# A change to a kernel

A Trainium2 kernel in raw Bass. Each change is traced through the code before it is run; then its result is given, and at the end why.

## The inputs

From the reference program:

~~~python
D_MODEL = 1024
BATCH = 1
SEQ = 1024
DEPTH = 1
DEC_BATCH = 8
DEC_SEQ = 1
PAST_LEN = 4096
PAGE_SIZE = 128
D_CONV = 512
CONV_W = 3
N_HEADS = 8
Q_LORA = 384
KV_LORA = 256
NOPE_DIM = 64
ROPE_DIM = 32
V_DIM = 64
QK_DIM = NOPE_DIM + ROPE_DIM
ROPE_BASE = 10000.0
ATTN_SCALE = QK_DIM ** -0.5
Q_BLOCK = 128
N_GROUPS = 4
EXP_PER_GROUP = 8
N_EXPERTS = N_GROUPS * EXP_PER_GROUP
TOP_K = 2
D_EXPERT = 512
MOE_BLOCK = 128
DN_ALPHA = (2 * DEPTH) ** 0.25
DN_BETA = (8 * DEPTH) ** -0.25
LN_EPS = 1e-5
RMS_EPS = 1e-6
_IN_SPLITS = (D_CONV, 2 * D_CONV, 3 * D_CONV, 3 * D_CONV + Q_LORA,
              3 * D_CONV + Q_LORA + KV_LORA, 3 * D_CONV + Q_LORA + KV_LORA + ROPE_DIM,
              3 * D_CONV + Q_LORA + KV_LORA + ROPE_DIM + D_MODEL)
IN_COLS = 3 * D_CONV + Q_LORA + KV_LORA + ROPE_DIM + 2 * D_MODEL
kernel_name = 'hybrid_conv_mla_hmoe_step'
~~~

The reference program's inputs, by name, type and shape:

~~~text
x_prompt: float32 [1, 1024, 1024]
x_sample: float32 [8, 1, 1024]
cache_ckv: float32 [1, 320, 128, 256]
cache_krope: float32 [1, 320, 128, 32]
state_conv: float32 [1, 8, 2, 512]
page_table: int32 [8, 32]
w_in: float32 [1, 1024, 4256]
conv_w: float32 [1, 3, 512]
q_norm_g: float32 [1, 384]
w_uq: float32 [1, 384, 768]
kv_norm_g: float32 [1, 256]
w_uk: float32 [1, 256, 8, 64]
w_uv: float32 [1, 256, 8, 64]
w_br_conv: float32 [1, 512, 1024]
w_br_attn: float32 [1, 512, 1024]
w_o: float32 [1, 1024, 1024]
ln1_g: float32 [1, 1024]
ln1_b: float32 [1, 1024]
router_w_group: float32 [1, 1024, 4]
router_b_group: float32 [1, 4]
router_w_expert: float32 [1, 1024, 32]
router_b_expert: float32 [1, 32]
w_gate: float32 [1, 32, 1024, 512]
w_up: float32 [1, 32, 1024, 512]
w_down: float32 [1, 32, 512, 1024]
ln2_g: float32 [1, 1024]
ln2_b: float32 [1, 1024]
~~~

## The kernel

This version passes the check below. Parts that the changes do not touch are left out, as marked.

~~~python
from contextlib import ExitStack
import numpy as np
import concourse.bass as bass
from concourse import mybir
F32 = mybir.dt.float32
I32 = mybir.dt.int32
U32 = mybir.dt.uint32
ALU = mybir.AluOpType
ACT = mybir.ActivationFunctionType
AX_X = mybir.AxisListType.X
ds = bass.ds
P = 128
D = 1024
SEQ = 1024
NS = 8
T = SEQ + NS
NT = SEQ // P + 1
KD = D // P
DC = 512
NH = 8
QL_ = 384
CL = 256
NOPE, ROPE, VD = 64, 32, 64
# ... lines 24 to 28 left out
NLD = NPG // RT
PAST = PAGE * NPG
NKG = NPG // 4
NG, EG = 4, 8
NE = NG * EG
FE = 512
ALPHA = 2.0 ** 0.25
# ... lines 36 to 41 stand in the diff
C_Q = 3 * DC
C_KV = C_Q + QL_
C_KR = C_KV + CL
C_GC = C_KR + ROPE
C_GA = C_GC + D
# ... lines 47 to 51 left out
    def link(self, ins):
        self.n += 1
        ins.then_inc(self.sem, 1)
        self.eng.wait_ge(self.sem, self.base + self.n)
# ... lines 56 to 61 left out
def build(nc, a):
    ctx = ExitStack()
    with ctx:
        def sem(name):
            return ctx.enter_context(nc.semaphore(name))
        arena = ctx.enter_context(nc.sbuf_tensor("arena", [P, 53200], F32))
        psum = ctx.enter_context(nc.psum_tensor("psum", [P, 8, 512], F32))
        ctx.enter_context(nc.allow_non_contiguous_dma(reason="small vectors laid out over partitions"))
        def at(off, *shape):
            n = int(np.prod(shape))
            v = arena[:, off:off + n]
# ... lines 73 to 87 left out
        xT = at(Z0, KD, T)
        h_sb = at(Z0, NT, D)
        z = Zone(Z1, Z2)
        sq = z(5, T)
        rs = z(2, T)
        z = Zone(Z2, Z3)
        x_in = [z(D) for _ in range(NT - 1)] + [at(Z3, D)]
        kr_tmp = at(Z3 + D, 2, T)
        z = Zone(Z3, Z4)
        convT = z(4, T)
        oT = z(4, T)
        wring = z(6, KD, P)
        ckv_off = z.o
        ckvT = z(2, T)
        kr_off = z.o
        krT = z(T)
        cq_off = z.o
        cqT = z(3, T)
        cosT = z(T)
        sinT = z(T)
# ... lines 108 to 110 left out
        v_sb = z(SEQ // P, NH, VD)
        gate_st = [z(T), at(free3 + 2 * (CL + ROPE), T)]
        qT = z(2, T)
        z = Zone(Z2, Z3)
        rec_all = at(Z2, 4, SEQ)
        prob = z(2, SEQ)
        probT = z(2, SEQ // P, P)
        kT = z(2, SEQ)
# ... lines 119 to 121 left out
        rope_tmp = ring45.rearrange("p a c -> p (a c)")[:, 0:T]
# ... lines 123 to 133 left out
        z = Zone(Z0 + KD * T, Z1)
# ... lines 135 to 139 left out
        u_sb = z(T + 2)
        acc = z(T)
# ... lines 142 to 154 left out
        gate_in = z(4, T)
        mT = at(Z1, KD, T)
        wo_sb = at(Z2, KD, D)
        z = Zone(HALF_W, Z4)
        xr = z(3, D)
        ln_t = z(2, D)
        ln1g, ln1b = z(D), z(D)
        hT = z(2, KD, P)
        w_r = z(KD, NG + NE)
# ... lines 164 to 172 left out
        sig_x, act_x = act_t[:, 0:CL], sig[:, 0:CL]
        hid = z(2, FE)
        hhT = z(2, 4, P)
        yo = z(2, D)
# ... lines 177 to 183 stand in the diff
        r_cmp = z(NE, NE)
        o_cmp = z(NOVER, NE)
        row_i2, blk_i = z(2, NT), z(2, NT)
        row_f2, blk_f = z(2, NT), z(2, NT)
        fin = h_sb
# ... lines 189 to 191 left out
        ones = z(P)
# ... lines 193 to 213 left out
        self_s = z(NS * NH)
        a_max = z(16)
        a_neg = z(16)
        a_sum = st_nat[:, 0:64]
# ... lines 218 to 230 stand in the diff
        mv = z(2, 2)
        wts, p_sum = z(2, NT), z(NT)
        d_f, slot_of = z(2, NT), z(2, NT)
        tok_i, tok_f = z(NT), z(NT)
        iota_i, iota_f = z(P), z(P)
        blk_tok, w_slot = z(NBLK), z(NBLK)
# ... lines 237 to 241 left out
        pad_row, blk_pad = z(1), z(NBLK)
        blk_at = z(NBLK)
# ... lines 244 to 248 left out
        x_ld = [sem(f"x_ld{i}") for i in range(3)]
# ... lines 250 to 269 left out
        v_done, v_act = sem("v_done"), sem("v_act")
        k_done = sem("k_done")
        chunk_done, chunk_act = sem("chunk_done"), sem("chunk_act")
        q_dve, k_act, k_dve = sem("q_dve"), sem("k_act"), sem("k_dve")
# ... lines 274 to 296 left out
        sg_act = sem("sg_act")
        y_done, yc_dve, ya_dve, m_dve = sem("y_done"), sem("yc_dve"), sem("ya_dve"), sem("m_dve")
        ln1_ld = sem("ln1_ld")
        wo_done, r_dve, var_dve, sd_act = sem("wo_done"), sem("r_dve"), sem("var_dve"), sem("sd_act")
# ... lines 301 to 306 stand in the diff
        ord_dve = sem("ord_dve")
        xg_ld = [sem("xg_ld0"), sem("xg_ld1")]
        te_done, te_act, te_dve = sem("te_done"), sem("te_act"), sem("te_dve")
        g_done, u_done, gs_act, gm_dve, hu_dve = sem("g_done"), sem("u_done"), sem("gs_act"), sem("gm_dve"), sem("hu_dve")
# ... lines 311 to 313 left out
        ow_ld, ox_ld, ov_out = sem("ow_ld"), sem("ox_ld"), sem("ov_out")
        wt_rdy, ws_done, ws_dve = sem("wt_rdy"), sem("ws_done"), sem("ws_dve")
        g_dve, f_dve, f_out, mom_act = sem("g_dve"), sem("f_dve"), sem("f_out"), sem("mom_act")
        f_ld = x_ld + w_ld
        F_BASE = [16 * 2 * (NT // 3)] * 3 + [b + 16 * (KD // 2) for b in GATE_BASE] + [32, 48]
        ah_act, ah_out = sem("ah_act"), [sem("ah_out0"), sem("ah_out1")]
        LAST = [NT - 1] + list(range(NT - 1))
        TILE = LAST
        waste = [xgT[:, 0, :, :].rearrange("p k n -> p (k n)"), xgT[:, 1, :, :].rearrange("p k n -> p (k n)")]
        gates = nc.dram_tensor("gates", (KD, 2, P, T), F32).ap()
        h_rows = nc.dram_tensor("h_rows", (T, D), F32).ap()
        rec_rows = nc.dram_tensor("rec_rows", (NH * (SEQ // P), P), F32).ap()
        sums = nc.dram_tensor("sums", (T + P, D), F32).ap()
        block = ctx.enter_context(nc.Block())
        NQ = SEQ // P
# ... lines 329 to 344 left out
        FIXED, FULL, MID = 2, 10, 20
        kinds = {"f": iter(range(FIXED, FULL)), "m": iter(range(FULL, MID)), "h": iter(range(MID, NE))}
        RANK = [next(kinds["h"])] + list(range(FIXED)) + [next(kinds[c]) for c in "hfmhfmhfmhmhfm" * 2 + "h"]
        assert sorted(RANK) == list(range(NE))
# ... lines 349 to 352 left out
        assert T * NE < FIRST
        def full(n):
            return RANK[n] < FULL
        def three(n):
            return FULL <= RANK[n] < MID
        def room(n):
            return P if full(n) else 3 * P // 4 if three(n) else P // 2
# ... lines 360 to 397 left out
        ABOVE, AT_RANK, MORE = NT + 1, NT + 2, NT + 3
        NPRE, SUM_KV, SUM_Q = 8, 3, 7
        third = lambda v: v.rearrange("p (b n) -> p b n", n=SP3)
        def bset(s, rows=P, lo=0):
            return psum[lo:lo + rows, 3 * s:3 * s + 3, 0:SP3]
        @block.sync
        def _(sp):
            def load_x(t):
                r = rows_of(t)
                if t >= 3:
                    sp.wait_ge(x_ld[t % 3], 16 * (t // 3))
                src = a["x_prompt"][0, t * P:(t + 1) * P, :] if t < NT - 1 else a["x_sample"][:, 0, :]
                sp.dma_start(x_in[t][0:r], src).then_inc(x_ld[t % 3], 16)
# ... lines 411 to 467 left out
            sp.wait_ge(q_dve, NH)
# ... lines 469 to 498 left out
            sp.dma_start(wo_sb, a["w_o"][0].rearrange("(k p) n -> p k n", p=P)).then_inc(wuv_ld, 16)
# ... lines 500 to 507 left out
            def load_residual(n):
                t = TILE[n]
                src = a["x_prompt"][0, t * P:(t + 1) * P, :] if t < NT - 1 else a["x_sample"][:, 0, :]
                sp.dma_start(xr[0:rows_of(t), n % 3, :], src).then_inc(x_ld[n % 3], 16)
# ... lines 512 to 514 left out
            sp.dma_start(ln1g, a["ln1_g"][0].partition_broadcast(P)).then_inc(ln1_ld, 16)
            sp.dma_start(ln1b, a["ln1_b"][0].partition_broadcast(P)).then_inc(ln1_ld, 16)
            sp.dma_start(w_r[:, :, 0:NG], rw("router_w_group")).then_inc(ln1_ld, 16)
            sp.dma_start(w_r[:, :, NG:NG + NE], rw("router_w_expert")).then_inc(ln1_ld, 16)
            sp.dma_start(r_bias[:, 0:NG], a["router_b_group"][0].partition_broadcast(P)).then_inc(ln1_ld, 16)
            sp.dma_start(r_bias[:, NG:NG + NE], a["router_b_expert"][0].partition_broadcast(P)).then_inc(ln1_ld, 16)
# ... lines 521 to 529 left out
            for n, t in enumerate(TILE):
                sp.wait_ge(h_dve, n + 1)
                sp.dma_start(h_rows[t * P:t * P + rows_of(t), :], h_sb[0:rows_of(t), t, :]).then_inc(h_out, 16)
                if n + 3 < NT:
                    load_residual(n + 3)
            sp.wait_ge(lg_done, NT)
            sp.wait_ge(h_dve, NT)
# ... lines 537 to 542 left out
            def expert_at(n):
                return sp.value_load(order[0:1, RANK[n]:RANK[n] + 1].bitcast(I32), min_val=0, max_val=NE - 1)
# ... lines 545 to 547 left out
            sp.wait_ge(ws_dve, 1)
# ... lines 549 to 556 left out
            with sp.If(sp.value_load(ov_on[0:1, 0:1].bitcast(I32), min_val=0, max_val=1)):
                with sp.Fori(0, NOVER) as o:
                    on = sp.value_load(ov_on[0:1, ds(o, 1)].bitcast(I32), min_val=0, max_val=1)
                    with sp.If(on):
                        e = sp.value_load(ov_e[0:1, ds(o, 1)].bitcast(I32), min_val=0, max_val=NE - 1)
# ... lines 562 to 569 left out
            for n, t in enumerate(LAST):
# ... lines 571 to 583 left out
        def _(pool):
            pool.memset(ident, 0.0).then_inc(pool_const, 1)
            pool.memset(ones, 1.0).then_inc(pool_const, 1)
# ... lines 587 to 591 left out
            pool.affine_select(out=ident, in_=ident, compare_op=ALU.not_equal, fill=1.0, base=0,
# ... lines 593 to 606 left out
            pool.dma_start(pt_i.bitcast(I32), a["page_table"].rearrange("b (g q) -> q (b g)", q=RT)).then_inc(idx_i, 16)
            pool.memset(sel, 1.0).then_inc(pool_sel, 1)
            pool.iota(row_i.bitcast(I32), pattern=[[0, 1]], base=0, channel_multiplier=1).then_inc(pool_sel, 1)
# ... lines 610 to 617 left out
            def load_cache(b):
                for g in range(NLD):
                    off = bass.IndirectOffsetOnAxis(ap=cache_idx[:, b * NLD + g:b * NLD + g + 1].bitcast(U32), axis=0)
                    pool.indirect_dma_start(kn[b % 2][:, g, :, :].rearrange("p r c -> p (r c)"), None, ckv_rows, off).then_inc(kn_ld[b % 2][g], 16)
                    pool.indirect_dma_start(kr_in[b % 2][:, g, :], None, kr_rows, off).then_inc(kn_ld[b % 2][g], 16)
# ... lines 623 to 627 left out
            for c in range(4):
                pool.tensor_tensor(oT[:, c, 0:SEQ], oT[:, c, 0:SEQ], rec_all[:, c, :], ALU.mult).then_inc(on_pool, 1)
# ... lines 630 to 635 left out
            pool.wait_ge(ue_out, 32)
            pool.wait_ge(m_dve, KD)
            for v, c in ((m1, 0.0), (m2, 0.0), (m12, 0.0), (cum[:, 0, :], 0.0), (gx, 0.0), (lg, -3e38)):
                pool.memset(v, c).then_inc(pool_rt, 1)
# ... lines 640 to 652 stand in the diff
            pool.wait_ge(xg_clear, 1)
            pool.wait_ge(blk_dve, 1)
            for q in range(2):
                pool.wait_ge(ah_out[q], 16 * ((NT - q + 1) // 2))
            for e in range(NE + 4):
# ... lines 658 to 664 stand in the diff
                    if e >= 5:
                        pool.wait_ge(rows_out, 16 * (e - 4))
                    add_rows(RANK[e - 4], e % 2, rows_out, room(e - 4))
            pool.wait_ge(te_done, NE)
            pool.wait_ge(rows_out, 16 * NE)
            with pool.If(pool.value_load(ov_on[0:1, 0:1].bitcast(I32), min_val=0, max_val=1)):
                for o in range(NOVER):
# ... lines 672 to 678 stand in the diff
            pool.memset(pad_row, 0.0).then_inc(sums_whole, 1)
        @block.tensor
        def _(pe):
            mm = nc.tensor.matmul
            pe.wait_ge(pool_const, NPC)
            def turn_x(t):
                r = rows_of(t)
                pe.wait_ge(x_ld[t % 3], 16 * (t // 3 + 1))
# ... lines 687 to 709 left out
            def square_sums(s, lo, hi):
                pe.wait_ge(sq_ready, hi)
                for k in range(lo, hi):
                    for b in range(3):
                        ins = mm(psum[:, 3 * s + b, 0:SP3], ones, sq[:, k, b * SP3:(b + 1) * SP3], start=(k == lo), stop=(k == hi - 1))
# ... lines 715 to 736 left out
            for t in range(NT):
                r = rows_of(t)
                if t < NQ:
# ... lines 740 to 743 left out
                    ins.then_inc(v_done, 1)
# ... lines 745 to 785 left out
            def scores(p, i, hh):
                n = 2 * (NQ * p + i) + hh
                if i == 0:
                    pe.wait_ge(q_dve, 2 * p + hh + 1)
                    pe.wait_ge(k_act, p + 1)
                    pe.wait_ge(k_dve, p + 1)
# ... lines 792 to 897 left out
            def turn_rope(b, half):
                par = b % 2
                pe.wait_ge(kn_ld[par][2 * half], 32 * (b // 2) + 32)
                pe.wait_ge(kn_ld[par][2 * half + 1], 32 * (b // 2) + 32)
                if b or half:
                    pe.wait_ge(krt_act, 2 * b + half)
# ... lines 904 to 992 left out
            with pe.Fori(0, KD // 2) as i:
                for par in range(2):
                    j = 2 * i + par
                    for g, (src, free) in enumerate(((convT, yc_dve), (oT, ya_dve))):
# ... lines 997 to 1002 left out
            def out_proj(n, lo=0, hi=KD):
                t = TILE[n]
                if n >= 2 and lo == 0:
                    pe.wait_ge(r_dve, n - 1)
                for k in range(lo, hi):
                    if t == NT - 1:
                        for q in range(4):
                            ins = mm(psum[32 * q:32 * q + NS, 2 * (n % 2), 0:CL], mT[:, k, SEQ:T], wo_sb[:, k, q * CL:(q + 1) * CL],
                                     start=(k == 0), stop=(k == KD - 1), skip_group_check=True)
                    else:
                        for c in range(2):
# ... lines 1014 to 1029 stand in the diff
                    ins = mm(psum[0:r, 6 + n % 2, 0:NG + NE], hT[:, n % 2, k, 0:r], w_r[:, k, :], start=(k == 0), stop=(k == KD - 1))
                ins.then_inc(lg_done, 1)
# ... lines 1032 to 1052 stand in the diff
            pe.wait_ge(sel_dve, AT_RANK)
            mm(psum[0:1, 4, 0:NE], iota_p[0:NE], at_rank[0:NE], start=True, stop=True).then_inc(pos_done, 1)
            pe.wait_ge(sel_dve, MORE)
            mm(psum[:, 5, 0:NE + 1], more_w[0:NE], tri[0:NE, 0:NE + 1], start=True, stop=True).then_inc(pos_done, 1)
            for n in range(2 * NT):
# ... lines 1058 to 1064 stand in the diff
                    ins = nc.tensor.transpose(psum[:, k // 4, (k % 4) * P:(k % 4) * P + rows], xg[0:rows, par, k:D:KD], ident[0:rows, 0:rows])
                return ins
            def up(bank, w, xpar):
                for k in range(KD):
                    ins = mm(psum[:, bank, :], xgT[:, xpar, k, :], w[:, k, :], start=(k == 0), stop=(k == KD - 1))
# ... lines 1070 to 1080 left out
            def turn_hidden(par, rows=P):
                for k in range(4):
                    ins = nc.tensor.transpose(psum[:, 4, k * P:k * P + rows], hid[0:rows, par, k:FE:4], ident[0:rows, 0:rows])
# ... lines 1084 to 1091 left out
                    for n in range(2):
                        ins = mm(psum[64 * n:64 * n + 64, 5 + n, :], hhT[:, par, k, 0:64], w[:, k, n * 512:(n + 1) * 512], start=(k == 0), stop=(k == 3))
                return ins
            def down_rest(w, par):
# ... lines 1096 to 1106 stand in the diff
                pe.wait_ge(te_act, n + 1)
                pe.wait_ge(te_dve, n + 1)
                pe.wait_ge(gm_dve, n)
                if full(n):
# ... lines 1111 to 1122 left out
            def rows_in(n):
                pe.wait_ge(xg_ld[n % 2], 16 * (n // 2 + 1))
                turn_block(n % 2, room(n)).then_inc(te_done, 1)
            def down_proj(n):
                pe.wait_ge(we_ld[(3 * n + 2) % RING], landed(3 * n + 2))
                pe.wait_ge(th_act, n + 1)
                pe.wait_ge(y_act, n)
                pe.wait_ge(y_dve, n)
# ... lines 1131 to 1137 stand in the diff
                if n + 1 < NE:
                    rows_in(n + 1)
                if n:
                    down_proj(n - 1)
                pe.wait_ge(hu_dve, n + 1)
                pe.wait_ge(th_act, n)
                turn_hidden(n % 2, room(n)).then_inc(th_done, 1)
# ... lines 1145 to 1147 left out
            with pe.If(pe.value_load(ov_on[0:1, 0:1].bitcast(I32), min_val=0, max_val=1)):
                with pe.Fori(0, NOVER) as o:
                    on = pe.value_load(ov_on[0:1, ds(o, 1)].bitcast(I32), min_val=0, max_val=1)
                    with pe.If(on):
                        pe.wait_ge(ox_ld, 16 * o + 16)
# ... lines 1153 to 1163 left out
        def _(act):
# ... lines 1165 to 1169 left out
            for k, dsts in enumerate((((0, ckvT[:, 0, :]), (1, ckvT[:, 1, :])), ((4, cqT[:, 0, :]), (5, cqT[:, 1, :]), (6, cqT[:, 2, :])))):
# ... lines 1171 to 1175 left out
            for t in range(NT):
                r = rows_of(t)
                if t < NQ:
                    act.wait_ge(v_done, t + 1)
# ... lines 1180 to 1259 left out
            def rope_turned(b, half):
                act.wait_ge(krt_done, 2 * b + half + 1)
                nc.scalar.copy(krt_s[:, half, :], psum[:, 5, :]).then_inc(krt_act, 1)
# ... lines 1263 to 1306 left out
            for n, t in enumerate(TILE):
                r = rows_of(t)
                act.wait_ge(var_dve, n + 1)
                nc.scalar.activation(rsm[0:r, n % 2, 1:2], rsm[0:r, n % 2, 0:1], ACT.Sqrt).then_inc(sd_act, 1)
# ... lines 1311 to 1325 stand in the diff
                    ins = nc.scalar.copy(xgT[:, par, 4 * n:4 * n + 4, 0:rows], psum[:, n, :].rearrange("p (k n) -> p k n", n=P)[:, :, 0:rows])
                return ins
            def gate_sig(rows=P):
                return nc.scalar.activation(sig[0:rows], psum[0:rows, 2, :], ACT.Sigmoid)
            def hidden_turned(par, rows=P):
                return nc.scalar.copy(hhT[:, par, :, 0:rows], psum[:, 4, :].rearrange("p (k n) -> p k n", n=P)[:, :, 0:rows])
            def weighted(blk, par, n):
                return nc.scalar.activation(yo[:, par, n * 512:(n + 1) * 512], psum[:, 5 + n, :], ACT.Copy, scale=w_slot[:, ds(blk, 1)])
            def down_out(n):
# ... lines 1335 to 1337 left out
                r, c = main(n), RANK[n]
# ... lines 1339 to 1341 left out
                nc.scalar.activation(yo[0:r, n % 2, 0:512], psum[0:r, 5, :], ACT.Copy, scale=w_slot[0:r, c:c + 1]).then_inc(y_act, 1)
            def rows_left(n):
                act.wait_ge(te_done, n + 1)
                rows_turned(n % 2, (0,), room(n)).then_inc(te_act, 1)
            rows_left(0)
            for n in range(NE):
# ... lines 1348 to 1354 left out
                if n == 1:
                    act.wait_ge(ws_dve, 2)
# ... lines 1357 to 1359 left out
                hidden_turned(n % 2, room(n)).then_inc(th_act, 1)
            down_out(NE - 1)
            act.wait_ge(rows_out, 16 * NE)
            with act.If(act.value_load(ov_on[0:1, 0:1].bitcast(I32), min_val=0, max_val=1)):
                with act.Fori(0, NOVER) as o:
                    on = act.value_load(ov_on[0:1, ds(o, 1)].bitcast(I32), min_val=0, max_val=1)
# ... lines 1366 to 1384 left out
            def deviation(n):
                t = LAST[n]
                r = rows_of(t)
                act.wait_ge(var_dve, NT + n + 1)
                nc.scalar.activation(sd9[0:r, t, 1:2], sd9[0:r, t, 0:1], ACT.Sqrt, bias=eps[0:r], scale=-1.0).then_inc(sd_act, 1)
# ... lines 1390 to 1396 left out
        def _(dve):
            chain = Chain(dve, dve_chain)
            link = chain.link
            tt, stt = nc.vector.tensor_tensor, nc.vector.scalar_tensor_tensor
# ... lines 1401 to 1414 left out
            link(tt(krT[0:ROPE, :], kr_tmp[0:ROPE, 0, :], kr_tmp[0:ROPE, 1, :], ALU.add))
            for k, (xs, g, n, width, at_step) in enumerate(((ckvT, kvg, 2, CL, SUM_KV), (cqT, qg, 3, QL_, SUM_Q))):
                if k == 1:
# ... lines 1418 to 1424 left out
                    nc.vector.tensor_copy(pt_f, pt_i.bitcast(I32)).then_inc(idx_f, 1)
                    for c in range(3):
                        if c == 2:
                            dve.wait_ge(idx_done, 1)
                            nc.vector.tensor_scalar(cache_idx.bitcast(I32), psum[:, 7, 0:NS * NLD], float(P // RT), row_f, ALU.mult, ALU.add).then_inc(idx_ready, 1)
# ... lines 1430 to 1432 left out
                nc.vector.tensor_scalar(third(rs[:, k, :]), bset(1), 1.0 / width, RMS_EPS, ALU.mult, ALU.add).then_inc(setev[1], 1)
# ... lines 1434 to 1442 left out
            def rotate(h, par, pair):
# ... lines 1444 to 1447 left out
                tt(q[NOPE:QK, :], q[NOPE:QK, :], rope_tmp[NOPE:QK, :], ALU.add).then_inc(q_dve, 1)
                nc.vector.tensor_copy(q_bd[NOPE * par:NOPE * (par + 1), ds(pair, 1), par, :].rearrange("p a b -> p (a b)"), q[0:NOPE, SEQ:T])
                dve.wait_ge(q_dve, h + 1)
# ... lines 1451 to 1465 left out
            def k_right(p):
                dve.wait_ge(k_done, p + 1)
                nc.vector.tensor_copy(kT[0:NOPE, 1, :], scores_ps(0)[NOPE:2 * NOPE]).then_inc(k_dve, 1)
# ... lines 1469 to 1474 left out
            for p in range(NPAIR):
# ... lines 1476 to 1478 left out
                for i in range(NQ):
# ... lines 1480 to 1489 left out
                    if i == NQ - 1 and not more:
                        dve.wait_ge(exp_act, 2 * NQ * NPAIR)
                        nc.vector.reciprocal(a_rec, a_sum).then_inc(rec_step, 1)
# ... lines 1493 to 1507 left out
            tt(s_self[0:ROPE, 2, :].rearrange("p (b h) -> p b h", h=NH), q_rot[0:ROPE, :, 0, :],
               krT[0:ROPE, SEQ:T].rearrange("p (b o) -> p b o", o=1).broadcast_to([ROPE, NS, NH]), ALU.mult).then_inc(small_left, 1)
# ... lines 1510 to 1584 left out
            over_q = lambda v, n: v.rearrange("p (o h) -> p o h", o=1).broadcast_to([NS, n, NH])
# ... lines 1586 to 1588 left out
            tt(c_dif[0:NS, 0:4, :], by_q(0), over_q(c_top[0:NS], 4), ALU.subtract)
            tt(c_dif[0:NS, 4, :], self_t[0:NS], c_top[0:NS], ALU.subtract).then_inc(small_left, 1)
            link(nc.vector.memset(c_pad[0:NS], 0.0))
            link(nc.vector.tensor_reduce(c_eye, ident.rearrange("p (q x) -> p x q", x=32)[:, 0:NH, :], AX_X, ALU.add))
            dve.wait_ge(small_left, EXP_LEFT)
            link(tt(c_lw[0:NS], c_w[0:NS, 0:4, :], by_q(P), ALU.mult))
            link(nc.vector.tensor_reduce(c_tot[0:NS], c_lw[0:NS].rearrange("p q h -> p h q"), AX_X, ALU.add))
            link(tt(c_tot[0:NS], c_tot[0:NS], c_w[0:NS, 4, :], ALU.add))
            link(nc.vector.reciprocal(c_rec[0:NS], c_tot[0:NS]))
# ... lines 1598 to 1603 left out
            tt(c_diag, eye_h(psum[:, 5, 2 * P:2 * P + NS]).broadcast_to([P, NS, NH]),
               c_eye.rearrange("p (o h) -> p o h", o=1).broadcast_to([P, NS, NH]), ALU.mult).then_inc(small_left, 1)
# ... lines 1606 to 1608 left out
            for hh in range(2):
                ins = nc.vector.tensor_copy(oT[VD * hh:VD * (hh + 1), :, SEQ:T], psum[0:VD, 6, 0:NH * NS].rearrange("p (i a b) -> p a i b", a=2, b=NS)[:, hh, :, :])
            ins.then_inc(small_left, 1)
            with dve.Fori(0, KD // 2) as i:
                chain.enter(i, 0)
                for par in range(2):
# ... lines 1615 to 1623 left out
                    tt(mT[:, ds(j, 1), :].rearrange("p a n -> p (a n)"), gate_in[:, 2 * par, :], gate_in[:, 2 * par + 1, :], ALU.add).then_inc(m_dve, 1)
                chain.leave(KD // 2)
            dve.wait_ge(pool_rt, 9)
            link(nc.vector.tensor_copy(iota_f, iota_i.bitcast(I32)))
            link(nc.vector.tensor_copy(tok_f, tok_i.bitcast(I32)))
            link(nc.vector.tensor_scalar(iota_i[:, 0:NE].bitcast(I32), iota_i[:, 0:NE].bitcast(I32), 3, None, ALU.logical_shift_right))
            link(nc.vector.tensor_copy(egroup, iota_i[:, 0:NE].bitcast(I32)))
            link(nc.vector.tensor_scalar(key_f, iota_f[:, 0:NE], -1.0, None, ALU.mult))
            for e in range(FIXED):
                link(nc.vector.memset(key_f[:, e:e + 1], float((FIXED - e) * FIRST)))
            link(tt(above[0:NE], key_f[0:NE], ident[0:NE, 0:NE], ALU.mult))
            link(nc.vector.tensor_reduce(key_c[0:NE], above[0:NE], AX_X, ALU.add))
            link(tt(at_rank[0:NE], iota_f[0:NE, 0:NE], ident[0:NE, 0:NE], ALU.mult))
            link(nc.vector.tensor_reduce(iota_p[0:NE], at_rank[0:NE], AX_X, ALU.add))
            link(nc.vector.tensor_scalar(blk_at, iota_f[:, 0:NBLK], float(P), None, ALU.mult))
            ts = nc.vector.tensor_scalar
            def stats(v, r, s):
                link(nc.vector.bn_stats(bst[0:r, 0, :], v[:, 0:512]))
                link(nc.vector.bn_stats(bst[0:r, 1, :], v[:, 512:D]))
                link(nc.vector.bn_aggr(mv[0:r, s, :], bst[0:r]))
                return ts(rsm[0:r, s, 0:1], mv[0:r, s, 1:2], LN_EPS, None, ALU.add)
            def norm1(n):
                t = TILE[n]
                r, s = rows_of(t), n % 2
                v = ln_t[0:r, s, :]
                dve.wait_ge(x_ld[n % 3], 16 * (NT // 3 + n // 3 + 1))
                dve.wait_ge(wo_done, n + 1)
# ... lines 1651 to 1655 left out
                stt(out=v, in0=xr[0:r, n % 3, :], scalar=ALPHA, in1=mixed, op0=ALU.mult, op1=ALU.add).then_inc(r_dve, 1)
                dve.wait_ge(r_dve, n + 1)
                stats(v, r, s).then_inc(var_dve, 1)
                link(stt(out=v, in0=v, scalar=mv[0:r, s, 0:1], in1=ln1g[0:r], op0=ALU.subtract, op1=ALU.mult))
# ... lines 1660 to 1665 stand in the diff
                lgt, let = psum[0:r, 6 + n % 2, 0:NG], psum[0:r, 6 + n % 2, NG:NG + NE]
                tt(lg[0:r, 0:NG], lgt, r_bias[0:r, 0:NG], ALU.add)
                tt(le[0:r], let, r_bias[0:r, NG:NG + NE], ALU.add).then_inc(lg_dve, 1)
# ... lines 1669 to 1692 stand in the diff
            pos = psum[:, 0, 0:NT * NE].rearrange("p (t e) -> p t e", e=NE)
            link(stt(out=key_p[0:NE], in0=psum[0:NE, 1, 64:65], scalar=float(NE), in1=key_c[0:NE], op0=ALU.mult, op1=ALU.add))
            link(stt(out=key, in0=psum[:, 1, 0:NE], scalar=float(NE), in1=key_f, op0=ALU.mult, op1=ALU.add))
            ts(above[0:NE], key[0:NE], key_p[0:NE], None, ALU.is_lt).then_inc(sel_dve, 1)
            dve.wait_ge(pos_done, 2)
            link(nc.vector.tensor_copy(rank_p[0:NE], psum[0:NE, 3, 64:65]))
            ts(at_rank[0:NE], iota_f[0:NE, 0:NE], rank_p[0:NE], None, ALU.is_equal).then_inc(sel_dve, 1)
            def width(out, by):
                link(ts(out, by, float(FULL), None, ALU.is_lt))
                link(stt(out=out, in0=by, scalar=float(MID), in1=out, op0=ALU.is_lt, op1=ALU.add))
                link(ts(out, out, float(P // 4), float(P // 2), ALU.mult, ALU.add))
            width(cap_p[0:NE], rank_p[0:NE])
            link(tt(more_p[0:NE], psum[0:NE, 1, 64:65], cap_p[0:NE], ALU.subtract))
# ... lines 1706 to 1711 stand in the diff
            dve.wait_ge(pos_done, 3)
            nc.vector.tensor_copy(order[0:1].bitcast(I32), psum[0:1, 4, 0:NE]).then_inc(ord_dve, 1)
            link(stt(out=r_d, in0=over_t(rank), scalar=float(P), in1=pos, op0=ALU.mult, op1=ALU.add))
            dve.wait_ge(pos_done, 4)
            link(stt(out=skip, in0=psum[:, 5, 0:NE], scalar=float(NE), in1=rank, op0=ALU.add, op1=ALU.subtract))
            link(stt(out=skip, in0=skip, scalar=float(P), in1=cap, op0=ALU.mult, op1=ALU.subtract))
            link(tt(r_t, r_t, over_t(skip), ALU.mult))
            link(tt(r_d, r_d, r_t, ALU.add))
            for k, m in enumerate((m1, m2)):
                link(tt(r_t, r_d, m, ALU.mult))
                link(nc.vector.tensor_reduce(d_f[:, k, :], r_t, AX_X, ALU.add))
            link(nc.vector.tensor_copy(slot_of.bitcast(I32), d_f))
            link(ts(row_i2.bitcast(I32), slot_of.bitcast(I32), P - 1, None, ALU.bitwise_and))
            link(nc.vector.tensor_copy(row_f2, row_i2.bitcast(I32)))
# ... lines 1726 to 1735 stand in the diff
            link(nc.vector.tensor_reduce(p_sum, gx[:, :, 0:NG], AX_X, ALU.add))
            link(ts(wts[:, 0, :], e2, 1.0, None, ALU.add))
# ... lines 1738 to 1747 stand in the diff
            link(tt(o_cmp, over_o(total), iota_f[:, 0:NOVER].rearrange("p (o e) -> p o e", e=1).broadcast_to([P, NOVER, NE]), ALU.is_le))
            link(nc.vector.tensor_reduce(ov_f, o_cmp, AX_X, ALU.add))
# ... lines 1750 to 1756 stand in the diff
            nc.vector.tensor_copy(w_low[64:P], w_slot[0:64, 0:NE]).then_inc(ws_dve, 1)
            def swiglu(n):
                dve.wait_ge(gs_act, n + 1)
                if full(n):
# ... lines 1761 to 1774 left out
            def rows_right(n):
                dve.wait_ge(te_done, n + 1)
                r = room(n)
                nc.vector.tensor_copy(xgT[:, n % 2, 4:8, 0:r], psum[:, 1, :].rearrange("p (k n) -> p k n", n=P)[:, :, 0:r]).then_inc(te_dve, 1)
            def down_right(n):
# ... lines 1780 to 1782 left out
                c, r = RANK[n], main(n)
                lo = P - r
                if three(n):
                    for q in (0, 1):
                        ts(yo[64:96, n % 2, q * CL:(q + 1) * CL], psum[32 * q:32 * q + 32, 6, 0:CL], w_rest[32 * q:32 * q + 32, c:c + 1], None, ALU.mult)
                w = w_slot if full(n) else w_low
                ts(yo[0:r, n % 2, 512:D], psum[lo:lo + r, 6, :], w[lo:lo + r, c:c + 1], None, ALU.mult).then_inc(y_dve, 1)
            rows_right(0)
            for n in range(NE):
# ... lines 1792 to 1796 left out
                if n == 1:
                    dve.wait_ge(ws_dve, 2)
# ... lines 1799 to 1802 left out
            with dve.If(dve.value_load(ov_on[0:1, 0:1].bitcast(I32), min_val=0, max_val=1)):
                with dve.Fori(0, NOVER) as o:
                    on = dve.value_load(ov_on[0:1, ds(o, 1)].bitcast(I32), min_val=0, max_val=1)
# ... lines 1806 to 1812 left out
            link(nc.vector.memset(eps, LN_EPS))
            def centred(n):
# ... lines 1815 to 1819 left out
                stt(out=sd9[0:r, t, 0:1], in0=mean, scalar=mean, in1=sq9[0:r, t:t + 1], op0=ALU.mult, op1=ALU.subtract).then_inc(var_dve, 1)
                stt(out=v, in0=v, scalar=mean, in1=ln2g[0:r], op0=ALU.subtract, op1=ALU.mult).then_inc(g_dve, 1)
            def finished(n):
# ... lines 1823 to 1825 left out
                dve.wait_ge(sd_act, NT + n + 1)
                link(nc.vector.reciprocal(sd9[0:r, t, 0:1], sd9[0:r, t, 1:2]))
                dve.wait_ge(g_dve, n + 1)
                stt(out=v, in0=v, scalar=sd9[0:r, t, 0:1], in1=ln2b[0:r], op0=ALU.mult, op1=ALU.add).then_inc(f_dve, 1)
# ... lines 1830 to 1837 left out
OUTS = [("y_prompt", (1, SEQ, D)), ("y_sample", (NS, 1, D)), ("new_ckv_prompt", (1, 1, SEQ, CL)),
        ("new_krope_prompt", (1, 1, SEQ, ROPE)), ("new_conv_prompt", (1, 1, 2, DC)),
        ("new_ckv_sample", (1, NS, 1, CL)), ("new_krope_sample", (1, NS, 1, ROPE)), ("new_conv_sample", (1, NS, 2, DC))]
def rope_tables():
    pos = np.concatenate([np.arange(SEQ), np.full(NS, PAST)]).astype(np.float32)
    half = ROPE // 2
    inv = (np.float32(10000.0) ** (-(np.arange(half, dtype=np.float32) * np.float32(2.0) / np.float32(ROPE)))).astype(np.float32)
    ang = inv[np.arange(P) % half][:, None] * pos[None, :]
    sign = np.where(np.arange(P) % ROPE < half, -1.0, 1.0).astype(np.float32)[:, None]
# ... lines 1847 to 1861 left out
~~~

## The check

Each version is built for the chip and then run in the instruction-level simulator with its race detector on. The run must end, and the outputs must be finite and agree with the reference within bounds. A version can fail by a data race, a semaphore race, a deadlock, NaN or inf, wrong values, a read of memory that it has not written, or a refusal by the build. The simulator fills memory that was never written with NaN and refuses most reads of bytes that still belong to an earlier tile.

## Change 1, to the kernel above

~~~diff
--- before.py
+++ after.py
@@ -36,6 +36,7 @@
 LN_EPS, RMS_EPS = 1e-5, 1e-6
 NOVER = (2 * T - 1) // P
 NBLK = NE + NOVER
+SOON = 3
 SP3 = T // 3
 NEG = -1e30
 C_B, C_C, C_H = 0, DC, 2 * DC
@@ -177,7 +178,10 @@
         oh_at = z.o
         assert oh_at == ring_at[2]
         oh_row = z(2 * NT, P)
-        oh_blk, oh_w = z(2 * NT, NBLK), z(2 * NT, NBLK)
+        oh_all = z(2 * NT, 2, NBLK)
+        oh_blk, oh_w = oh_all[:, :, 0, :], oh_all[:, :, 1, :]
+        oh_first = z(2 * NT, SOON)
+        first_at, first_tok, first_pad = z(SOON), z(SOON), z(SOON)
         r_pos, r_d, r_t = z(NT, NE), z(NT, NE), z(NT, NE)
         extra, skip, ob = z(NE), z(NE), z(2, NE)
         count, key, rank, cap = z(NE), z(NE), z(NE), z(NE)
@@ -218,13 +222,13 @@
         a_rec = st_nat[:, 64:128]
         rec_t = st_nat[0:64, 128:256]
         z = Zone(small, END)
-        m1, m2, m12 = z(NT, NE), z(NT, NE), z(NT, NE)
+        m_both, m12 = z(2, NT, NE), z(NT, NE)
+        m1, m2 = m_both[:, 0, :, :], m_both[:, 1, :, :]
         cum = z(NT + 1, NE)
         egroup = z(NE)
         r_bias = z(NG + NE)
         lg, le, lem = z(8), z(NE), z(NE)
         g8, g8i, t8, t8i = z(8), z(8), z(8), z(8)
-        chosen = z(3)
         gx = z(NT, 8)
         rsm = z(2, 4)
         bst = z(2, 6)
@@ -301,6 +305,8 @@
         h_dve, h_out = sem("h_dve"), sem("h_out")
         ht_done, ht_act, lg_done, lg_dve = sem("ht_done"), sem("ht_act"), sem("lg_done"), sem("lg_dve")
         pool_rt, sel_dve, gx_act = sem("pool_rt"), sem("sel_dve"), sem("gx_act")
+        wo_half, h_half, ht_right = v_done, q_dve, k_dve
+        WO_HALF, H_HALF, HT_RIGHT = SEQ // P + 1, NH + 1, NH // 2 + 1
         pos_done, oh_dve, tb_done, blk_dve = sem("pos_done"), sem("oh_dve"), sem("tb_done"), sem("blk_dve")
         we_ld = [sem(f"we_ld{i}") for i in range(6)] + wgate_ld
         WE_BASE = [0] * 6 + [16 * (NH // 2 + KD // 2)] * 4
@@ -640,13 +646,13 @@
             pool.iota(iota_i.bitcast(I32), pattern=[[1, P]], base=0, channel_multiplier=0).then_inc(pool_rt, 1)
             pool.iota(tok_i[:, 0:1].bitcast(I32), pattern=[[0, 1]], base=SEQ + 1, channel_multiplier=1).then_inc(pool_rt, 1)
             pool.iota(tok_i[:, 1:NT].bitcast(I32), pattern=[[P, NT - 1]], base=1, channel_multiplier=1).then_inc(pool_rt, 1)
-            def gather_block(blk, par, loaded, rows=P):
-                off = bass.IndirectOffsetOnAxis(ap=blk_tok[0:rows, blk:blk + 1].bitcast(U32), axis=0)
+            def gather_block(table, blk, par, loaded, rows=P):
+                off = bass.IndirectOffsetOnAxis(ap=table[0:rows, blk:blk + 1].bitcast(U32), axis=0)
                 pool.indirect_dma_start(xg[0:rows, par, :], None, h_rows, off, bounds_check=T - 1, oob_is_err=False).then_inc(loaded, 16)
             def add_rows(blk, par, out, rows=P):
                 off = bass.IndirectOffsetOnAxis(ap=blk_tok[0:rows, blk:blk + 1].bitcast(U32), axis=0)
                 pool.indirect_dma_start(sums, off, yo[0:rows, par, :], None, bounds_check=T - 1, oob_is_err=False, compute_op=ALU.add).then_inc(out, 16)
-            pool.wait_ge(pos_done, 1)
+            pool.wait_ge(sel_dve, NT)
             pool.wait_ge(h_out, 16 * NT)
             pool.wait_ge(ah_act, NT)
             pool.memset(xg, 0.0).then_inc(xg_clear, 1)
@@ -658,7 +664,12 @@
                 if e < NE:
                     if e >= 2:
                         pool.wait_ge(te_done, e - 1)
-                    gather_block(RANK[e], e % 2, xg_ld[e % 2], room(e))
+                    if e == SOON:
+                        pool.wait_ge(blk_dve, 2)
+                    if e < SOON:
+                        gather_block(first_tok, e, e % 2, xg_ld[e % 2], room(e))
+                    else:
+                        gather_block(blk_tok, RANK[e], e % 2, xg_ld[e % 2], room(e))
                 if e >= 4:
                     pool.wait_ge(y_act, e - 3)
                     pool.wait_ge(y_dve, e - 3)
@@ -672,7 +683,7 @@
                     with pool.If(pool.value_load(ov_on[0:1, o:o + 1].bitcast(I32), min_val=0, max_val=1)):
                         if o > 0:
                             pool.wait_ge(te_done, NE + o)
-                        gather_block(NE + o, 0, ox_ld)
+                        gather_block(blk_tok, NE + o, 0, ox_ld)
                         pool.wait_ge(y_act, NE + o + 1)
                         add_rows(NE + o, 0, ov_out)
                         pool.wait_ge(ov_out, 16 * o + 16)
@@ -1014,16 +1025,32 @@
                             ins = mm(psum[:, 2 * (n % 2) + c, :], mT[:, k, t * P:(t + 1) * P], wo_sb[:, k, c * 512:(c + 1) * 512], start=(k == 0), stop=(k == KD - 1))
                 if hi == KD:
                     ins.then_inc(wo_done, 1)
+            def out_half(c):
+                n = NT - 1
+                if c == 0:
+                    pe.wait_ge(r_dve, n - 1)
+                for k in range(KD):
+                    ins = mm(psum[:, 2 * (n % 2) + c, :], mT[:, k, TILE[n] * P:(TILE[n] + 1) * P], wo_sb[:, k, c * 512:(c + 1) * 512], start=(k == 0), stop=(k == KD - 1))
+                ins.then_inc((wo_half, wo_done)[c], 1)
             def turn_h(n):
                 r = rows_of(TILE[n])
-                pe.wait_ge(h_dve, n + 1)
+                if n < NT - 1:
+                    pe.wait_ge(h_dve, n + 1)
                 pe.wait_ge(ht_act, n)
                 for k in range(KD):
+                    if n == NT - 1 and k == 0:
+                        pe.wait_ge(h_half, H_HALF)
+                    if n == NT - 1 and k == KD // 2:
+                        pe.wait_ge(h_dve, NT)
                     ins = nc.tensor.transpose(psum[:, 4 + k // 4, (k % 4) * P:(k % 4) * P + r], h_sb[0:r, TILE[n], k * P:(k + 1) * P], ident[0:r, 0:r])
+                    if n == NT - 1 and k == KD // 2 - 1:
+                        ins.then_inc(ht_done, 1)
                 ins.then_inc(ht_done, 1)
             def router(n):
                 r = rows_of(TILE[n])
                 pe.wait_ge(ht_act, n + 1)
+                if n == NT - 1:
+                    pe.wait_ge(ht_right, HT_RIGHT)
                 if n >= 2:
                     pe.wait_ge(lg_dve, n - 1)
                 for k in range(KD):
@@ -1032,21 +1059,28 @@
             pe.wait_ge(m_dve, KD)
             pe.wait_ge(wuv_ld, 32)
             out_proj(0)
-            for n in range(1, NT):
+            for n in range(1, NT - 1):
                 out_proj(n, 0, 6)
                 turn_h(n - 1)
                 out_proj(n, 6, KD)
                 if n == 1:
                     pe.wait_ge(ln1_ld, 96)
                 router(n - 1)
+            out_half(0)
+            turn_h(NT - 2)
+            out_half(1)
+            router(NT - 2)
             turn_h(NT - 1)
             router(NT - 1)
             pe.wait_ge(sel_dve, NT)
             every = lambda v: v.rearrange("p t e -> p (t e)")
+            for last, v in enumerate((cum[:, NT - 1, :], m12[:, NT - 1, :])):
+                mm(psum[:, 1, 0:NE], ones, v, start=(last == 0), stop=(last == 1))
+            for last, v in enumerate((cum[:, NT - 1, :], m12[:, NT - 1, :])):
+                ins = mm(psum[0:NE, 1, 64:65], v, ones[:, 0:1], start=(last == 0), stop=(last == 1))
+            ins.then_inc(pos_done, 1)
             mm(psum[:, 0, 0:NT * NE], tri, every(m12), start=True, stop=False)
             mm(psum[:, 0, 0:NT * NE], ones, every(cum[:, 0:NT, :]), start=False, stop=True)
-            mm(psum[:, 1, 0:NE], ones, cum[:, NT, :], start=True, stop=True)
-            mm(psum[0:NE, 1, 64:65], cum[:, NT, :], ones[:, 0:1], start=True, stop=True).then_inc(pos_done, 1)
             pe.wait_ge(sel_dve, ABOVE)
             mm(psum[:, 3, 0:NE], ones[0:NE, :], above[0:NE], start=True, stop=True)
             mm(psum[0:NE, 3, 64:65], above[0:NE], ones[0:NE, 0:1], start=True, stop=True).then_inc(pos_done, 1)
@@ -1058,7 +1092,7 @@
                 r = rows_of(TILE[n % NT])
                 if n % 3 == 0:
                     pe.wait_ge(oh_dve, n // 3 + 1)
-                ins = mm(psum[:, 2, 0:NBLK], oh_row[0:r, n, :], oh_blk[0:r, n, :], start=(n == 0), stop=(n == 2 * NT - 1))
+                ins = mm(psum[:, 2, 0:SOON], oh_row[0:r, n, :], oh_first[0:r, n, :], start=(n == 0), stop=(n == 2 * NT - 1))
             ins.then_inc(tb_done, 1)
             def turn_block(par, rows=P):
                 for k in range(KD):
@@ -1096,11 +1130,11 @@
                 for k in range(4):
                     for q in range(4):
                         mm(psum[32 * q:32 * q + 32, 6 - q // 2, 0:CL], hhT[:, par, k, 64:96], w[:, k, q * CL:(q + 1) * CL], start=(k == 0), stop=(k == 3))
-            def slot_weights():
+            def slot_tables():
                 pe.wait_ge(wt_rdy, 1)
                 for n in range(2 * NT):
                     r = rows_of(TILE[n % NT])
-                    ins = mm(psum[:, 7, 0:NBLK], oh_row[0:r, n, :], oh_w[0:r, n, :], start=(n == 0), stop=(n == 2 * NT - 1))
+                    ins = mm(psum[:, 7, 0:2 * NBLK], oh_row[0:r, n, :], oh_all[0:r, n, :, :].rearrange("p a c -> p (a c)"), start=(n == 0), stop=(n == 2 * NT - 1))
                 ins.then_inc(ws_done, 1)
             def gate_up(n):
                 pe.wait_ge(we_ld[3 * n % RING], landed(3 * n))
@@ -1131,7 +1165,7 @@
                 if three(n):
                     down_rest(ring(3 * n + 2), n % 2)
                 (down if full(n) else down_halves)(ring(3 * n + 2), n % 2).then_inc(d_done, 1)
-            slot_weights()
+            slot_tables()
             rows_in(0)
             for n in range(NE):
                 gate_up(n)
@@ -1311,15 +1345,17 @@
                 act.wait_ge(ht_done, n + 1)
                 if n >= 2:
                     act.wait_ge(lg_done, n - 1)
-                for c in range(2):
+                for c in range(2 if n < NT - 1 else 1):
                     ins = nc.scalar.copy(hT[:, n % 2, 4 * c:4 * c + 4, 0:r], psum[:, 4 + c, :].rearrange("p (k n) -> p k n", n=P)[:, :, 0:r])
                 ins.then_inc(ht_act, 1)
                 if n >= 2:
                     act.wait_ge(ah_out[n % 2], 16 * (n // 2))
+                if n == NT - 1:
+                    act.wait_ge(h_dve, NT)
                 nc.scalar.mul(ah[0:r, n % 2, :], h_sb[0:r, t, :], ALPHA).then_inc(ah_act, 1)
                 act.wait_ge(ah_act, n + 1)
                 act.dma_start(sums[t * P:t * P + r, :], ah[0:r, n % 2, :]).then_inc(ah_out[n % 2], 16)
-            act.wait_ge(sel_dve, NT)
+            act.wait_ge(sel_dve, ABOVE)
             nc.scalar.activation(gx, gx, ACT.Exp).then_inc(gx_act, 1)
             def rows_turned(par, banks, rows=P):
                 for n in banks:
@@ -1660,6 +1696,32 @@
                 dve.wait_ge(sd_act, n + 1)
                 link(nc.vector.reciprocal(rsm[0:r, s, 2:3], rsm[0:r, s, 1:2]))
                 stt(out=h_sb[0:r, t, :], in0=v, scalar=rsm[0:r, s, 2:3], in1=ln1b[0:r], op0=ALU.mult, op1=ALU.add).then_inc(h_dve, 1)
+            def norm_last():
+                n, s, t = NT - 1, (NT - 1) % 2, TILE[NT - 1]
+                v, x = ln_t[:, s, :], xr[:, n % 3, :]
+                dve.wait_ge(x_ld[n % 3], 16 * (NT // 3 + n // 3 + 1))
+                for c in range(2):
+                    half = slice(c * 512, (c + 1) * 512)
+                    dve.wait_ge(*((wo_half, WO_HALF), (wo_done, NT))[c])
+                    ins = stt(out=v[:, half], in0=x[:, half], scalar=ALPHA, in1=psum[:, 2 * s + c, :], op0=ALU.mult, op1=ALU.add)
+                    if c == 0:
+                        link(ins)
+                    else:
+                        ins.then_inc(r_dve, 1)
+                        dve.wait_ge(r_dve, NT)
+                    link(nc.vector.bn_stats(bst[:, c, :], v[:, half]))
+                link(nc.vector.bn_aggr(mv[:, s, :], bst))
+                ts(rsm[:, s, 0:1], mv[:, s, 1:2], LN_EPS, None, ALU.add).then_inc(var_dve, 1)
+                link(stt(out=v, in0=v, scalar=mv[:, s, 0:1], in1=ln1g, op0=ALU.subtract, op1=ALU.mult))
+                dve.wait_ge(sd_act, n + 1)
+                link(nc.vector.reciprocal(rsm[:, s, 2:3], rsm[:, s, 1:2]))
+                for c in range(2):
+                    half = slice(c * 512, (c + 1) * 512)
+                    stt(out=h_sb[:, t, half], in0=v[:, half], scalar=rsm[:, s, 2:3], in1=ln1b[:, half], op0=ALU.mult, op1=ALU.add).then_inc((h_half, h_dve)[c], 1)
+            def turned_last():
+                dve.wait_ge(ht_done, NT + 1)
+                dve.wait_ge(lg_done, NT - 2)
+                nc.vector.tensor_copy(hT[:, (NT - 1) % 2, 4:8, :], psum[:, 5, :].rearrange("p (k n) -> p k n", n=P)).then_inc(ht_right, 1)
             def choose(n):
                 r = rows_of(TILE[n])
                 dve.wait_ge(lg_done, n + 1)
@@ -1669,24 +1731,29 @@
                 dve.wait_ge(lg_dve, n + 1)
                 link(nc.vector.max(g8[0:r], lg[0:r]))
                 link(nc.vector.max_index(g8i[0:r].bitcast(U32), g8[0:r], lg[0:r]))
-                link(ts(gx[0:r, n, 0:NG], lg[0:r, 0:NG], g8[0:r, 0:1], None, ALU.subtract))
-                link(nc.vector.tensor_copy(chosen[0:r, 0:1], g8i[0:r, 0:1].bitcast(U32)))
-                link(ts(lem[0:r], egroup[0:r], chosen[0:r, 0:1], -3e38, ALU.not_equal, ALU.mult))
-                link(tt(lem[0:r], lem[0:r], le[0:r], ALU.add))
+                link(tt(lem[0:r], egroup[0:r], g8i[0:r, 0:1].bitcast(U32).broadcast_to([r, NE]), ALU.not_equal))
+                link(stt(out=lem[0:r], in0=lem[0:r], scalar=-3e38, in1=le[0:r], op0=ALU.mult, op1=ALU.add))
                 link(nc.vector.max(t8[0:r], lem[0:r]))
                 link(nc.vector.max_index(t8i[0:r].bitcast(U32), t8[0:r], lem[0:r]))
+                link(tt(m_both[0:r, :, n, :], iota_f[0:r, 0:NE].rearrange("p (o e) -> p o e", o=1).broadcast_to([r, 2, NE]),
+                        t8i[0:r, 0:2].bitcast(U32).rearrange("p (k o) -> p k o", o=1).broadcast_to([r, 2, NE]), ALU.is_equal))
+                picked = tt(m12[0:r, n, :], m1[0:r, n, :], m2[0:r, n, :], ALU.add)
+                if n == NT - 1:
+                    picked.then_inc(sel_dve, 1)
+                else:
+                    link(picked)
+                    tt(cum[:, n + 1, :], cum[:, n, :], m12[:, n, :], ALU.add).then_inc(sel_dve, 1)
+                ts(gx[0:r, n, 0:NG], lg[0:r, 0:NG], g8[0:r, 0:1], None, ALU.subtract)
                 link(tt(gx[0:r, n, NG:NG + 1], t8[0:r, 1:2], t8[0:r, 0:1], ALU.subtract))
-                link(nc.vector.tensor_copy(chosen[0:r, 1:3], t8i[0:r, 0:2].bitcast(U32)))
-                for k, m in enumerate((m1, m2)):
-                    link(ts(m[0:r, n, :], iota_f[0:r, 0:NE], chosen[0:r, 1 + k:2 + k], None, ALU.is_equal))
-                link(tt(m12[0:r, n, :], m1[0:r, n, :], m2[0:r, n, :], ALU.add))
-                tt(cum[:, n + 1, :], cum[:, n, :], m12[:, n, :], ALU.add).then_inc(sel_dve, 1)
                 dve.wait_ge(sel_dve, n + 1)
             dve.wait_ge(ln1_ld, 96)
             norm1(0)
-            for n in range(1, NT):
+            for n in range(1, NT - 1):
                 norm1(n)
                 choose(n - 1)
+            norm_last()
+            choose(NT - 2)
+            turned_last()
             choose(NT - 1)
             dve.wait_ge(pos_done, 1)
             over_t = lambda v: v.rearrange("p (o e) -> p o e", o=1).broadcast_to([P, NT, NE])
@@ -1706,6 +1773,8 @@
             link(ts(more_i[0:NE].bitcast(I32), more_p[0:NE], 0.0, float(P - 1), ALU.max, ALU.add))
             link(ts(more_i[0:NE].bitcast(I32), more_i[0:NE].bitcast(I32), 7, None, ALU.logical_shift_right))
             nc.vector.tensor_copy(more_w[0:NE], more_i[0:NE].bitcast(I32).broadcast_to([NE, P])).then_inc(sel_dve, 1)
+            for j in range(SOON):
+                link(nc.vector.memset(first_at[:, j:j + 1], float(P * RANK[j])))
             link(nc.vector.tensor_copy(rank, psum[:, 3, 0:NE]))
             width(cap, rank)
             link(tt(r_t, pos, over_t(cap), ALU.is_ge))
@@ -1726,10 +1795,12 @@
             link(tt(blk_f, d_f, row_f2, ALU.subtract))
             wide = lambda v, c: v.rearrange("p k (t o) -> p (k t) o", o=1).broadcast_to([P, 2 * NT, c])
             cols = lambda v: v.rearrange("p (o c) -> p o c", o=1).broadcast_to([P, 3, v.shape[1]])
+            every_cols = lambda v, c: v.rearrange("p (o c) -> p o c", o=1).broadcast_to([P, 2 * NT, c])
+            tok_of = lambda c: tok_f.rearrange("p (t o) -> p t o", o=1).broadcast_to([P, NT, c])
+            link(tt(oh_first, every_cols(first_at, SOON), wide(blk_f, SOON), ALU.is_equal))
+            for k in range(2):
+                link(tt(oh_first[:, k * NT:(k + 1) * NT, :], oh_first[:, k * NT:(k + 1) * NT, :], tok_of(SOON), ALU.mult))
             for n in range(0, 2 * NT, 3):
-                link(tt(oh_w[:, n:n + 3, :], cols(blk_at), wide(blk_f, NBLK)[:, n:n + 3, :], ALU.is_equal))
-                tok = tok_f[:, n % NT:n % NT + 3].rearrange("p (t o) -> p t o", o=1).broadcast_to([P, 3, NBLK])
-                link(tt(oh_blk[:, n:n + 3, :], oh_w[:, n:n + 3, :], tok, ALU.mult))
                 tt(oh_row[:, n:n + 3, :], cols(iota_f), wide(row_f2, P)[:, n:n + 3, :], ALU.is_equal).then_inc(oh_dve, 1)
             dve.wait_ge(gx_act, 1)
             e2 = gx[:, :, NG:NG + 1].rearrange("p t o -> p (t o)")
@@ -1738,10 +1809,13 @@
             link(tt(wts[:, 0, :], wts[:, 0, :], p_sum, ALU.mult))
             link(nc.vector.reciprocal(wts[:, 0, :], wts[:, 0, :]))
             link(tt(wts[:, 1, :], wts[:, 0, :], e2, ALU.mult))
+            dve.wait_ge(tb_done, 1)
+            link(ts(first_pad, psum[:, 2, 0:SOON], 0.0, float(T + 1), ALU.is_equal, ALU.mult))
+            stt(out=first_tok.bitcast(I32), in0=psum[:, 2, 0:SOON], scalar=-1.0, in1=first_pad, op0=ALU.add, op1=ALU.add).then_inc(blk_dve, 1)
+            link(tt(oh_w, every_cols(blk_at, NBLK), wide(blk_f, NBLK), ALU.is_equal))
+            for k in range(2):
+                link(tt(oh_blk[:, k * NT:(k + 1) * NT, :], oh_w[:, k * NT:(k + 1) * NT, :], tok_of(NBLK), ALU.mult))
             tt(oh_w, oh_w, wide(wts, NBLK), ALU.mult).then_inc(wt_rdy, 1)
-            dve.wait_ge(tb_done, 1)
-            link(ts(blk_pad, psum[:, 2, 0:NBLK], 0.0, float(T + 1), ALU.is_equal, ALU.mult))
-            stt(out=blk_tok.bitcast(I32), in0=psum[:, 2, 0:NBLK], scalar=-1.0, in1=blk_pad, op0=ALU.add, op1=ALU.add).then_inc(blk_dve, 1)
             total = ob[:, 0, :]
             link(nc.vector.tensor_copy(total, psum[:, 5, 1:NE + 1]))
             over_o = lambda v: v.rearrange("p (o e) -> p o e", o=1).broadcast_to([P, NOVER, NE])
@@ -1750,7 +1824,9 @@
             link(ts(ov_e.bitcast(I32), ov_f, float(NE - 1), None, ALU.min))
             link(ts(ov_on.bitcast(I32), iota_f[:, 0:NOVER], total[:, NE - 1:NE], None, ALU.is_lt))
             dve.wait_ge(ws_done, 1)
-            nc.vector.tensor_copy(w_slot, psum[:, 7, 0:NBLK]).then_inc(ws_dve, 1)
+            link(ts(blk_pad, psum[:, 7, 0:NBLK], 0.0, float(T + 1), ALU.is_equal, ALU.mult))
+            stt(out=blk_tok.bitcast(I32), in0=psum[:, 7, 0:NBLK], scalar=-1.0, in1=blk_pad, op0=ALU.add, op1=ALU.add).then_inc(blk_dve, 1)
+            nc.vector.tensor_copy(w_slot, psum[:, 7, NBLK:2 * NBLK]).then_inc(ws_dve, 1)
             dve.wait_ge(ws_dve, 1)
             for q in range(4):
                 nc.vector.tensor_copy(w_rest[32 * q:32 * q + 32], w_slot[64:96, 0:NE])
~~~

### Trace

1. The hunks in order.
   - `SOON = 3`.
   - `oh_all` replaces `oh_blk`/`oh_w` at the same size. `oh_first`, `first_at`, `first_tok` and `first_pad` are new in the zone that begins at `ring_at[2]`.
   - `m_both` holds `m1`/`m2`; `chosen` goes.
   - `wo_half`, `h_half`, `ht_right` alias `v_done`, `q_dve`, `k_dve`.
   - Pool: `gather_block` takes a table, the wait moves from `pos_done` to `sel_dve`, and blocks 0 to 2 use `first_tok`.
   - PE: `out_half`, split `turn_h`, extra `router` wait, two-part totals in bank 1, `SOON` columns in bank 2, `2*NBLK` columns in bank 7.
   - ACT: half copy for the last tile, `h_dve` wait, `ABOVE` wait.
   - DVE: `norm_last`, `turned_last`, reworked `choose`, first tables, then full tables from bank 7.

2. Do the borrowed semaphores have the right bases? `v_done` gets one increment per `t < NQ`, so 8, and `WO_HALF` is 9. `q_dve` gets `NH` = 8 and `H_HALF` is 9. `k_dve` gets one per pair, 4, and `HT_RIGHT` is 5. The same engine adds the old and new increments in each case. The printed lines agree.

3. Last-tile handshake, NT = 9, n = 8, `TILE[8]` = 7, 128 rows. PE runs `out_half(0)`, `turn_h(7)`, `out_half(1)`, `router(7)`, `turn_h(8)`, `router(8)`. `out_half(0)` waits `r_dve` >= 7, so `norm1(6)` has left banks 0 and 1. `turn_h(7)` needs `h_dve` 8 from `norm1(7)`, which comes before `norm_last` on DVE. `norm_last` needs `v_done` 9 and `wo_done` 9, neither of which depends on `choose(7)`. No cycle forms.

4. `ht_done` reaches 8 after tile 7, 9 after k = 3 of tile 8, 10 at the end. ACT waits 9 and copies bank 4 only; DVE waits `NT + 1` = 10 and copies bank 5. While ACT reads bank 4, PE is writing bank 5, a different bank. `hT` slot 0 was last read by `router(6)`; both copies wait for `lg_done` 7. `router(8)` waits `ht_act` 9 and `ht_right` 5. ACT's `h_sb` read gains `act.wait_ge(h_dve, NT)`, which covers the second half.

5. `norm_last` data: c = 0 links its `stt`, c = 1 waits `r_dve` 9, and each `bn_stats` is linked before `bn_aggr`. The scale is read after the linked reciprocal. The `x_ld` threshold is 16*(3+2+1) = 96, the formula of `norm1`. SP's store waits for `h_dve` 9, on the second half; VectorE is strict FIFO, so the first half precedes it.

6. `choose`: is a U32 index beside an fp32 operand wrong? The Trainium skill's vector page describes integer operands as converted to fp32, exact below 2^24; the indices are under 32. The masked value is 0 or -3e38 plus `le`, as before. The shapes `[r,2,NE]` match on both sides. `gx[..., 0:NG]` is written after the `sel_dve` increment. ACT now waits `ABOVE` = 10, incremented by a later DVE instruction after a linked one, so the late write is covered.

7. Totals: `cum[:, 8]` is complete at `sel_dve` 8 and `m12[:, 8]` at 9. Their sum through `ones` equals the dropped `cum[:, 9]`. The second `start` in bank 1 clears bits only after the first group is finished, and data stays. Bank 0 `pos` is now written after `pos_done` 1, but DVE reads it in `tt(r_t, pos, ...)` past `pos_done` 2, whose matmul follows in PE order, and matmuls complete in order. Closed.

8. Bank 2 and bank 7: DVE reads bank 2 after `tb_done` and before `wt_rdy`, and PE reaches expert work only after `slot_tables` waits `wt_rdy`. Bank 7 holds 96 columns, within 512. `blk_tok` is written before `blk_dve` 2, which Pool awaits at e = 3 ahead of `add_rows`. Counts agree.

9. Column meaning: `first_at[j]` = 128*RANK[j], compared with `blk_f`, the same base used by column `RANK[e]` of the full table. The two tables give the same tokens.

10. Lifetime of `first_tok`. The zone starts exactly at `ring_at[2]`. In words per partition: `oh_row` 18*128 = 2304; `oh_all` 18*2*48 = 1728, total 4032; `oh_first` 54, total 4086; `first_at` 4086 to 4088; `first_tok` 4089 to 4091; `first_pad` 4092 to 4094. A ring weight is read as `w[:, k, :]` for 8 k by 512, or 4 by 1024: 4096 words. So `first_tok` lies in the last words of ring slot 2, the down weight for n = 0 (`ring(3 * n + 2)`). The old `blk_tok` lives in the `small` zone, outside the ring.

11. When may SP fill slot 2? The printed gate is `sp.wait_ge(ws_dve, 1)`; the issuing lines after it are left out. That gate follows `ws_done`, so it protects `oh_row` and `oh_all` from PE and everything DVE reads earlier. Does it also protect Pool's reads of `first_tok`?

12. Pool at e = 0 and 1 gathers after `blk_dve` 1, `xg_clear` and the `ah_out` waits. At e = 2 it first waits `te_done` >= 1. That increment comes from `rows_in(0)`, which PE issues after `slot_tables()`. `ws_done` is raised at the end of `slot_tables()`; DVE then does two small operations, the copy, and `ws_dve` 1. So `ws_dve` 1 does not depend on `te_done` 1, on `xg_ld`, or on any gather. SP can start the 2 MiB load into slot 2 while Pool has not yet read `first_tok[:, 2:3]` as offsets. `down_proj(0)` only waits for the load, and so orders nothing before it.

13. Does another line order them? The changed Pool branch adds `blk_dve` 2 only at e = `SOON`, for `blk_tok`. No hunk touches SP. DMA arrival from SP and descriptor generation on Pool are separate; the Trainium skill's DMA page gives completion semaphores as the only ordering between transfers. A left-out SP wait on gather progress could close this, but the old code had no need of one in slot 2, since every tenant there was finished by `ws_dve` 1.

14. Remaining place: the zone grows by 63 words; its limit is left out, so no sum can be formed. The small zone loses three words.

15. Weighing: the handshakes, banks and arithmetic hold. The one open hazard is SP's weight write over `first_tok` against Pool's indirect reads, e = 2 above all, which nothing printed orders. A detector should report this even where timing is kind; wrong rows would be its effect otherwise. The forecast is a data race in SBUF.

Verdict before the run: it fails with a data race (chance of passing: 17 in 100).

### Result

The version failed with a data race.

~~~text
RaceCondition: Single-core race (core 0)
WRITE(arena) without proper synchronization with prior op READ(arena) that updates xg_ld0 to 16, but this WRITE only waited on xg_ld0 >= 0. The current op is SDMA packets on HWDGE queue of SP (qSPDynamicHW) engines 0,1,2,3,4,5,6,7,8,9,10,11,12,13,14,15 (#180 on engine 0).
Prior Instruction I-1281 :  PL DMACopy out=[dt.float32@arena_set+8192:[[53200, 64], [1, 1024]]] in=[dt.float32@h_rows_set:[[1024, 1032], [1, 1024]], dt.uint32@arena_set+21497:[[53200, 64], [1, 1]], R[Pool_val_1031_1279]] queue=qPoolDynamic mode=Copy oob_is_err=False cce_op=AluOpType.bypass single_packet=False ant_dge_precooked=False  update:S[xg_ld0]+=16
Current Instruction I-363 :  SP DMACopy wait:S[ws_dve]>=1 out=[dt.float32@arena_set+17408:[[53200, 128], [1, 4096]], R64[SP_bcreg0_lo:SP_bcreg0_hi]] in=[dt.float32@in_w_down_set:R[SP_tmp_358][[4096, 128], [1, 4096]], R64[SP_bcreg0_lo:SP_bcreg0_hi]] queue=qSPDynamicHW mode=Copy oob_is_err=True cce_op=AluOpType.bypass single_packet=False ant_dge_precooked=True  update:S[we_ld2]+=16
~~~

## Trying a fix

Steps 10 to 13 found it. The write covers 17408 to 21503; the offsets at 21497 (17408 + 4089) are `first_tok[:, 0:1]`, so the gather is e = 0, not only e = 2. `first_tok` needs a home outside the ring: the words of `chosen`.

~~~diff
--- before.py
+++ after.py
@@ -182,5 +182,5 @@
         oh_blk, oh_w = oh_all[:, :, 0, :], oh_all[:, :, 1, :]
         oh_first = z(2 * NT, SOON)
-        first_at, first_tok, first_pad = z(SOON), z(SOON), z(SOON)
+        first_at, first_pad = z(SOON), z(SOON)
         r_pos, r_d, r_t = z(NT, NE), z(NT, NE), z(NT, NE)
         extra, skip, ob = z(NE), z(NE), z(2, NE)
@@ -230,4 +230,5 @@
         lg, le, lem = z(8), z(NE), z(NE)
         g8, g8i, t8, t8i = z(8), z(8), z(8), z(8)
+        first_tok = z(SOON)
         gx = z(NT, 8)
         rsm = z(2, 4)
~~~

The weight load then shares no word with the gather offsets. The small zone returns to its earlier total, as `first_tok` takes the three words of `chosen`; `first_at` and `first_pad` are read only by VectorE ahead of `ws_dve` 1. The ring zone still grows by 60 words, and its far end and some loading gates are left out. A second race there is the main risk, but the printed order makes a pass likely. Chance of passing: 83 in 100.

The patched version passed the check.

The pass confirms the cause: with `first_tok` outside the ring the reported pair is gone, and no second race in the grown ring zone showed. The patched version was not run on a chip. It cures the fault by removing the shared bytes; no wait is added, so the load still need not wait for the early gathers. Nothing of the change is given up.

## Why change 1 failed

A write must be ordered after every earlier read of its bytes; the message says that this load waited only for `xg_ld0` >= 0, so not for the gather. Before the change the block gathers took their row indices from `blk_tok`, in the `small` zone, so `ws_dve` 1 did not have to cover Pool's reads of them.

A chip could be harmed too: the two transfers are on different queues, and the Trainium skill's DMA page gives the completion semaphore as the means to order them, so weight bits could serve as row indices.

The trace in hindsight. The forecast was right, and by the true cause. Step 10 decided it with the place of `first_tok`, and steps 11 and 12 with the dependence of `ws_dve` 1, which includes no gather.

One detail in steps 1 and 10 is false: the zone does not begin at `ring_at[2]`. `hid`, `hhT` and `yo` are taken from the same `z` just before `oh_at = z.o`, and the assert only places `oh_row` at `ring_at[2]`. The word count runs from `oh_row`, so it stands.

The emphasis of step 15, "e = 2 above all", is not the reported pair, which is e = 0. Column 2 would be at 21499; its read, behind `te_done` 1, is exposed as well, though no message names it.

Step 13 left open an unseen SP wait on gather progress; the message settles that against it for this load. Step 2 rested partly on left-out calls of `k_right`, and step 14 left the space sum open; the patched version passed with the same handshakes and a ring zone 60 words longer than before the change.

To carry over. When a new table is placed in scratch that a later write reuses, list every reader of the table, indirect-DMA offset reads included, and check that something orders the write after each of these reads, not only after those of the old tenants.
